# A change to a kernel

A Trainium2 kernel in Tile. Each change is traced through the code before it is run; then its result is given, and at the end why.

## The inputs

From the reference program:

~~~python
D_MODEL = 2048
BATCH = 1
SEQ = 256
DEPTH = 1
FOX_HEADS = 8
FOX_HEAD_DIM = 128
FOX_WIDTH = FOX_HEADS * FOX_HEAD_DIM
NSA_HEADS = 8
NSA_KV_GROUPS = 2
NSA_HPG = NSA_HEADS // NSA_KV_GROUPS
NSA_QK_DIM = 192
NSA_V_DIM = 128
NSA_WIDTH = NSA_HEADS * NSA_V_DIM
CMP_BLOCK = 32
CMP_STRIDE = 16
CMP_HIDDEN = 256
SEL_BLOCK = 64
SEL_TOPK = 16
SEL_LOCAL = 2
FORCE_SCORE = 1.0e4
WINDOW = 512
Q_BLOCK = 128
SEL_Q_CHUNK = 32
KV_K = NSA_KV_GROUPS * NSA_QK_DIM
KV_V = NSA_KV_GROUPS * NSA_V_DIM
D_FF = -(-(8 * D_MODEL) // (3 * 256)) * 256
RMS_EPS = 1e-6
IN_SPLITS = (FOX_WIDTH, FOX_WIDTH, FOX_WIDTH, FOX_HEADS,
             NSA_HEADS * NSA_QK_DIM, KV_K, KV_V, KV_K, KV_V, KV_K, KV_V,
             3 * NSA_HEADS, D_MODEL, D_MODEL)
D_IN = sum(IN_SPLITS)
kernel_name = "hybrid_fox_nsa_gated_parallel_block"
_drawn_inputs = setup_inputs
def setup_inputs(seed: int = 0) -> dict:
    key = jax.random.key(seed)
    ks = jax.random.split(key, 24)
    f32 = jnp.float32
    L = DEPTH
    def nrm(k, shape, fan_in):
        return jax.random.normal(k, shape, f32) * fan_in ** -0.5
    def gain(k, shape):
        return 1.0 + 0.02 * jax.random.normal(k, shape, f32)
    return {
        "x": jax.random.normal(ks[0], (BATCH, SEQ, D_MODEL), f32),
        "norm_attn": gain(ks[1], (L, D_MODEL)),
        "w_in": nrm(ks[2], (L, D_MODEL, D_IN), D_MODEL),
        "fox_f_bias": 3.0 + 0.1 * jax.random.normal(ks[3], (L, FOX_HEADS), f32),
        "fox_q_gain": gain(ks[4], (L, FOX_HEAD_DIM)),
        "fox_k_gain": gain(ks[5], (L, FOX_HEAD_DIM)),
        "nsa_q_gain": gain(ks[6], (L, NSA_QK_DIM)),
        "nsa_kc_gain": gain(ks[7], (L, NSA_QK_DIM)),
        "nsa_ks_gain": gain(ks[8], (L, NSA_QK_DIM)),
        "nsa_kw_gain": gain(ks[9], (L, NSA_QK_DIM)),
        "cmp_pe_k": 0.02 * jax.random.normal(ks[10], (L, CMP_BLOCK, NSA_QK_DIM), f32),
        "cmp_w1_k": nrm(ks[11], (L, CMP_BLOCK * NSA_QK_DIM, CMP_HIDDEN), CMP_BLOCK * NSA_QK_DIM),
        "cmp_w2_k": nrm(ks[12], (L, CMP_HIDDEN, NSA_QK_DIM), CMP_HIDDEN),
        "cmp_pe_v": 0.02 * jax.random.normal(ks[13], (L, CMP_BLOCK, NSA_V_DIM), f32),
        "cmp_w1_v": nrm(ks[14], (L, CMP_BLOCK * NSA_V_DIM, CMP_HIDDEN), CMP_BLOCK * NSA_V_DIM),
        "cmp_w2_v": nrm(ks[15], (L, CMP_HIDDEN, NSA_V_DIM), CMP_HIDDEN),
        "w_up_fox": nrm(ks[16], (L, FOX_WIDTH, D_MODEL), FOX_WIDTH),
        "w_up_nsa": nrm(ks[17], (L, NSA_WIDTH, D_MODEL), NSA_WIDTH),
        "w_out": nrm(ks[18], (L, D_MODEL, D_MODEL), D_MODEL),
        "norm_ffn": gain(ks[19], (L, D_MODEL)),
        "w_ffn_gate": nrm(ks[20], (L, D_MODEL, D_FF), D_MODEL),
        "w_ffn_up": nrm(ks[21], (L, D_MODEL, D_FF), D_MODEL),
        "w_ffn_down": nrm(ks[22], (L, D_FF, D_MODEL), D_FF),
    }
def setup_inputs(seed=0):
    import zlib
    import numpy as np
    out = dict(_drawn_inputs(seed))
    spreads = {}
    factors = {'norm_attn': 6.419,
     'fox_f_bias': 4.567,
     'fox_q_gain': 8.0,
     'fox_k_gain': 8.0,
     'nsa_q_gain': 8.0,
     'nsa_kc_gain': 8.0,
     'nsa_ks_gain': 8.0,
     'nsa_kw_gain': 8.0,
     'cmp_pe_k': 8.0,
     'cmp_pe_v': 43.274,
     'norm_ffn': 4.047}
    for name, (base, spread) in spreads.items():
        noise = np.random.default_rng([zlib.crc32(name.encode()), seed]).standard_normal(out[name].shape)
        drawn = base * np.exp(spread * noise) if base else spread * noise
        out[name] = __import__('jax').numpy.asarray(drawn.astype(out[name].dtype))
    for name, factor in factors.items():
        out[name] = (out[name] * factor).astype(out[name].dtype)
    return out
~~~

## The kernel

This version passes the check below. Parts that the changes do not touch are left out, as marked.

~~~python
from collections import deque
from contextlib import ExitStack
import concourse.bass as bass
import concourse.tile as tile
from concourse import mybir
from concourse.masks import make_identity
from concourse._compat import with_exitstack
F32 = mybir.dt.float32
F32R = mybir.dt.float32r
AF = mybir.ActivationFunctionType
ALU = mybir.AluOpType
AX = mybir.AxisListType
P = 128
D = 2048
KB = D // P
T = 256
NT = T // P
DFF = 5632
EPS = 1e-6
NEG = -1.0e30
FH, FD = 8, 128
NH, DK, DV = 8, 192, 128
NCB, STRIDE, CBLK, CHID = 15, 16, 32, 256
OFF_FQ, OFF_FK, OFF_FV, OFF_FL, OFF_NQ = 0, 1024, 2048, 3072, 3080
OFF_KC, OFF_VC, OFF_KS, OFF_VS, OFF_KW, OFF_VW = 4616, 5000, 5256, 5640, 5896, 6280
OFF_NG, OFF_GA, OFF_GB = 6536, 6560, 8608
RAW_BUFS, SPLIT_BUFS = 6, 5
LOAD_AHEAD, SPLIT_AHEAD = 8, 4
class Chunk:
    def __init__(self, src, nkb, n, mm, pre=None, done=None, need=None):
        self.src, self.nkb, self.n, self.mm = src, nkb, n, mm
        self.pre, self.done, self.need = pre, done, need
        self.raw = self.hi = self.lo = None
class Task:
    def __init__(self, gen):
        self.gen, self.wait, self.over = gen, 0, False
    def step(self):
        try:
            self.wait = next(self.gen) or 1
        except StopIteration:
            self.over = True
@with_exitstack
def hybrid_block(ctx: ExitStack, tc: tile.TileContext, x, norm_attn, w_in, fox_f_bias,
# ... lines 44 to 49 left out
     w_up_fox, w_up_nsa, w_out, norm_ffn, w_ffn_gate, w_ffn_up, w_ffn_down, out) = (
# ... lines 51 to 55 left out
    const = ctx.enter_context(tc.tile_pool(name="const", bufs=1))
    wpool = ctx.enter_context(tc.tile_pool(name="wpool", bufs=1))
    big = ctx.enter_context(tc.tile_pool(name="big", bufs=12))
    work = ctx.enter_context(tc.tile_pool(name="work", bufs=1))
    dram = ctx.enter_context(tc.tile_pool(name="dram", bufs=1, space=bass.MemoryType.DRAM))
    psum = ctx.enter_context(tc.tile_pool(name="psum", bufs=1, space=bass.MemoryType.PSUM))
    ctx.enter_context(tc.manual_schedule())
    uid = [0]
    def nm(s):
        uid[0] += 1
        return f"{s}_{uid[0]}"
    def u8(shape, dt=F32):
        return big.tile(shape, dt, tag="u8", name=nm("u8"), bufs=12)
    def wk(shape, tag, bufs, dt=F32):
        return work.tile(shape, dt, tag=tag, name=nm(tag), bufs=bufs)
    def bank(tag):
        tag = "acc" if tag == "acc" else "m"
        return psum.tile([P, 512], F32, tag=tag, name=nm(tag), bufs=4)
    xin = [u8([P, D]) for _ in range(NT)]
    def load_x(q):
        for t in range(NT):
            nc.sync.dma_start(xin[t][:, q * 512:(q + 1) * 512], x[t * P:(t + 1) * P, q * 512:(q + 1) * 512])
    vna = work.tile([16, P], F32, tag="pt", name="vna", bufs=2)
    nc.scalar.dma_start(vna, norm_attn.rearrange("(k p) -> k p", p=P))
    vec = work.tile([46, P], F32, tag="pt", name="vec", bufs=2)
    nc.vector.memset(vec, 0.0)
    nc.scalar.dma_start(vec[16:32, :], norm_ffn.rearrange("(k p) -> k p", p=P))
    row = lambda a: a.rearrange("(o p) -> o p", o=1)
    nc.scalar.dma_start(vec[32:33, :], row(fox_q_gain))
    nc.scalar.dma_start(vec[33:34, :], row(fox_k_gain))
    for j, g in enumerate((nsa_q_gain, nsa_kc_gain, nsa_ks_gain, nsa_kw_gain)):
        nc.scalar.dma_start(vec[34 + j:35 + j, :], row(g[0:P]))
        nc.scalar.dma_start(vec[38 + j:39 + j, 0:DK - P], row(g[P:DK]))
    pek = work.tile([16, 384], F32, tag="p3", name="pek", bufs=2)
    nc.scalar.dma_start(pek, cmp_pe_k.rearrange("(j i) d -> j (i d)", i=2))
    pev = work.tile([32, P], F32, tag="p3", name="pev", bufs=2)
    nc.scalar.dma_start(pev, cmp_pe_v)
    fbias = const.tile([P, FH], F32, name="fbias")
    nc.scalar.dma_start(fbias, fox_f_bias.partition_broadcast(P))
    ident = const.tile([P, P], F32, name="ident")
    make_identity(nc, ident)
    chunks = []
    tasks = []
    def spawn(gen):
        tk = Task(gen)
        tasks.append(tk)
        return tk
    def finish(tk):
        while not tk.over:
            tk.step()
        if tk in tasks:
            tasks.remove(tk)
    def slot():
        for tk in list(tasks):
            if tk.over:
                continue
            tk.wait -= 1
            if tk.wait <= 0:
                tk.step()
        tasks[:] = [tk for tk in tasks if not tk.over]
    def load(ch):
        ch.raw = wpool.tile([P, 1024], F32, tag="raw", name=nm("raw"), bufs=RAW_BUFS)
        nc.sync.dma_start(ch.raw[:, :ch.nkb * ch.n].rearrange("p (k n) -> p k n", k=ch.nkb),
                          ch.src.rearrange("(k p) n -> p k n", p=P))
    def split(ch):
        m = ch.nkb * ch.n
        hi = wpool.tile([P, 1024], F32R, tag="hi", name=nm("hi"), bufs=SPLIT_BUFS)
        lo = wpool.tile([P, 1024], F32R, tag="lo", name=nm("lo"), bufs=SPLIT_BUFS)
        nc.scalar.activation(hi[:, :m], ch.raw[:, :m], AF.Copy)
        nc.vector.tensor_tensor(lo[:, :m], ch.raw[:, :m], hi[:, :m].bitcast(F32), op=ALU.subtract)
        ch.hi = hi[:, :m].rearrange("p (k n) -> p k n", k=ch.nkb)
        ch.lo = lo[:, :m].rearrange("p (k n) -> p k n", k=ch.nkb)
    def gemm(src, c0, n, nkb, stat, done, need=None, order_last=False):
        accs = []
        res = []
        for kb0 in range(0, nkb, 2):
            first, last = kb0 == 0, kb0 + 2 >= nkb
            def pre(first=first):
                if first:
                    accs.extend(bank("acc") for _ in range(NT))
            def mm(ch, kb0=kb0, first=first, last=last):
                def one(t, j):
                    kb = kb0 + j
                    h, l = stat(kb, t, 0), stat(kb, t, 1)
                    o = accs[t][:, :n]
                    nc.tensor.matmul(o, h, ch.hi[:, j], start=first and j == 0, stop=False)
                    nc.tensor.matmul(o, h, ch.lo[:, j], start=False, stop=False)
                    nc.tensor.matmul(o, l, ch.hi[:, j], start=False, stop=last and j == 1)
                if last:
                    for t in range(NT):
                        for j in range(2):
                            one(t, j)
                else:
                    for j in range(2):
                        for t in range(NT):
                            one(t, j)
            fin = (lambda: done(accs)) if last else None
            nd = (lambda kb0=kb0: need(kb0)) if need else None
            res.append(Chunk(src[kb0 * P:(kb0 + 2) * P, c0:c0 + n], 2, n, mm, pre, fin, nd))
        return res
    vecT = const.tile([P, 46 + 48 + 32], F32, name="vecT")
    VA, VF, VQ, VK, VNA, VNB, VPK, VPV = 0, 16, 32, 33, 34, 38, 46, 94
    base = const.tile([P, 384], F32, name="base")
    maskF = const.tile([P, 384], F32, name="maskF")
    tri = const.tile([P, 256], F32, name="tri")
    slope = [2.0 ** -(h + 1) for h in range(NH)]
    nhalf = const.tile([P, 16], F32, name="nhalf")
    nc.gpsimd.memset(nhalf, -0.5)
    rx = const.tile([P, NT], F32, name="rx")
    rh = const.tile([P, NT], F32, name="rh")
    def constants():
        for o, t, n in ((0, 0, P), (P, 1, T)):
            nc.gpsimd.iota(base[:, o:o + n], pattern=[[1, n]], base=-t * P, channel_multiplier=-1,
                           allow_small_or_imprecise_dtypes=True)
            nc.gpsimd.memset(maskF[:, o:o + n], 0.0)
            for m in (base, maskF):
                nc.gpsimd.affine_select(out=m[:, o:o + n], in_=m[:, o:o + n], pattern=[[-1, n]],
                                        compare_op=ALU.is_ge, fill=NEG, base=t * P, channel_multiplier=1)
        nc.gpsimd.memset(tri, 1.0)
        nc.gpsimd.affine_select(out=tri[:, 0:P], in_=tri[:, 0:P], pattern=[[1, P]],
                                compare_op=ALU.is_ge, fill=0.0, base=0, channel_multiplier=-1)
    tp = bank("tp")
# ... lines 178 to 180 left out
        tp = bank("tp")
# ... lines 182 to 186 left out
    def act_tiles(n):
        return [None] * n
    def stat_of(tiles):
        return lambda kb, t, part: tiles[kb // 4][:, part, kb % 4, t * P:(t + 1) * P]
    def transpose_gain(dst, srcs, q, gcol):
        for half in range(2):
            b = bank("tp")
            for j in range(2):
                for t in range(NT):
                    c = q * 512 + (half * 2 + j) * P
                    nc.tensor.transpose(b[:, (j * 2 + t) * P:(j * 2 + t + 1) * P], srcs[t][:, c:c + P], ident)
            for j in range(2):
                k = half * 2 + j
                g = vecT[:, gcol + q * 4 + k:gcol + q * 4 + k + 1]
                s = b[:, j * 256:(j + 1) * 256]
                nc.scalar.activation(dst[:, 0, k], s, AF.Copy, scale=g)
                nc.vector.scalar_tensor_tensor(dst[:, 1, k], s, g, dst[:, 0, k].bitcast(F32),
                                               op0=ALU.mult, op1=ALU.subtract)
# ... lines 205 to 219 left out
    def row_ssq(dst, src):
        junk = wk([P, 512], "qs", 4)
        nc.scalar.activation(junk[:, :src.shape[-1]], src, AF.Square, accum_out=dst)
    xT = [u8([P, 2, 4, T], F32R) for _ in range(4)]
    def x_norm():
        ss = wk([P, 16], "sm", 12)
        yield 1
        for q in range(4):
            for t in range(NT):
                row_ssq(ss[:, t * 4 + q:t * 4 + q + 1], xin[t][:, q * 512:(q + 1) * 512])
            if q < 3:
                yield 1 if q == 2 else 2
        s2 = wk([P, 16], "sm", 12)
        nc.vector.tensor_reduce(s2[:, :NT], ss[:, :8].rearrange("p (t q) -> p t q", t=NT), axis=AX.X, op=ALU.add)
        rstd_from(rx, s2[:, :NT], D)
        vectors()
        yield 4
        constants()
    spawn(x_norm())
    st = {}
    def head_norm(acc, t, c0, nh, dk, scale):
        ss = wk([P, 16], "sm", 12)
        for j in range(nh):
            junk = wk([P, 512], "qs", 4)
            nc.scalar.activation(junk[:, :dk], acc[:, c0 + j * dk:c0 + (j + 1) * dk], AF.Square,
                                 scale=rx[:, t:t + 1], accum_out=ss[:, j:j + 1])
        r = wk([P, 16], "sm", 12)
        rstd_from(r[:, :nh], ss[:, :nh], dk)
        cf = wk([P, 16], "sm", 12)
        nc.vector.tensor_scalar(cf[:, :nh], r[:, :nh], rx[:, t:t + 1], float(scale), op0=ALU.mult, op1=ALU.mult)
        qs = wk([P, 512], "qs", 4)
        nc.vector.tensor_tensor(qs[:, :nh * dk].rearrange("p (h d) -> p h d", h=nh),
                                acc[:, c0:c0 + nh * dk].rearrange("p (h d) -> p h d", h=nh),
                                cf[:, :nh].unsqueeze(2).to_broadcast([P, nh, dk]), op=ALU.mult)
        return qs
    def fox_qk(accs, dst, h0, scale, gcol):
        qs = [head_norm(accs[t], t, 0, 4, FD, scale) for t in range(NT)]
        yield 2
        for t in range(NT):
            b = bank("tp")
            for j in range(4):
                nc.tensor.transpose(b[:, j * P:(j + 1) * P], qs[t][:, j * P:(j + 1) * P], ident)
            nc.scalar.activation(dst[:, h0:h0 + 4, t * P:(t + 1) * P], b.rearrange("p (h c) -> p h c", h=4),
                                 AF.Copy, scale=vecT[:, gcol:gcol + 1])
            yield 1
    def nsa_qk(accs, c0, nh, scale, gi, dsta, dstb):
        qs = [head_norm(accs[t], t, c0, nh, DK, scale) for t in range(NT)]
        yield 2
        for t in range(NT):
            b = bank("tp")
            for j in range(nh):
                nc.tensor.transpose(b[:, j * P:(j + 1) * P], qs[t][:, j * DK:j * DK + P], ident)
                nc.tensor.transpose(b[:64, (2 + j) * P:(3 + j) * P], qs[t][:, j * DK + P:(j + 1) * DK], ident)
            b3 = b.rearrange("p (h c) -> p h c", h=4)
            nc.scalar.activation(dsta(t), b3[:, :nh], AF.Copy, scale=vecT[:, VNA + gi:VNA + gi + 1])
            nc.vector.tensor_scalar(dstb(t), b3[:64, 2:2 + nh], vecT[:64, VNB + gi:VNB + gi + 1], None, op0=ALU.mult)
            yield 1
    def put(eng, dst, src, t):
        if eng == "a":
            nc.scalar.activation(dst, src, AF.Copy, scale=rx[:, t:t + 1])
        else:
            nc.vector.tensor_scalar(dst, src, rx[:, t:t + 1], None, op0=ALU.mult)
    kTa = const.tile([P, 2, 512], F32, name="kTa")
    kTb = const.tile([64, 2, 512], F32, name="kTb")
    vsw = const.tile([P, NT, 2, 2, DV], F32, name="vsw")
    def kv1(accs):
        tok = st["tok"] = u8([P, NT, 1024])
        for t in range(NT):
            put("a", tok[:, t, 0:512], accs[t], t)
            g3 = accs[t][:, 0:384].rearrange("p (g d) -> p g d", g=2)
            ext = tok[:, t, 640:896].rearrange("p (g d) -> p g d", g=2)
            put("v", ext[:, :, 0:64], g3[:, :, P:DK], t)
            put("v", ext[:, :, 64:P], g3[:, :, 0:64], t)
    def kv2(accs):
        tok = st["tok"]
        for t in range(NT):
            put("v", tok[:, t, 512:640], accs[t][:, 0:P], t)
        spawn(nsa_qk(accs, P, 2, 1.0, 2, lambda t: kTa[:, :, t * P:(t + 1) * P],
                     lambda t: kTb[:, :, t * P:(t + 1) * P]))
        st["xa"] = spawn(build_xa())
    def kv3(accs):
        for t in range(NT):
            put("v", vsw[:, t, 0].rearrange("p g d -> p (g d)"), accs[t][:, 0:256], t)
        spawn(nsa_qk(accs, 256, 1, 1.0, 3, lambda t: kTa[:, 0:1, 256 + t * P:256 + (t + 1) * P],
                     lambda t: kTb[:, 0:1, 256 + t * P:256 + (t + 1) * P]))
    def kv4(accs):
        for t in range(NT):
            put("v", vsw[:, t, 1].rearrange("p g d -> p (g d)"), accs[t][:, DK:DK + 256], t)
        st["gate"] = spawn(nsa_gates([accs[t][:, DK + 256:DK + 280] for t in range(NT)]))
        spawn(nsa_qk(accs, 0, 1, 1.0, 3, lambda t: kTa[:, 1:2, 256 + t * P:256 + (t + 1) * P],
                     lambda t: kTb[:, 1:2, 256 + t * P:256 + (t + 1) * P]))
    gcmp = const.tile([P, NT, NH], F32, name="gcmp")
    gsw = const.tile([P, NH, 4], F32, name="gsw")
    def nsa_gates(srcs):
        e = wk([P, NT, 24], "sg", 2)
        for t in range(NT):
            put("v", e[:, t], srcs[t], t)
        nc.scalar.activation(e, e, AF.Exp, scale=-1.0)
        nc.vector.tensor_scalar(e, e, 1.0, None, op0=ALU.add)
        g = wk([P, NT, 24], "sg", 2)
        nc.vector.reciprocal(g, e)
        g4 = g.rearrange("p t (h c) -> p t h c", c=3)
        nc.vector.tensor_copy(gcmp, g4[:, :, :, 0])
        for j, (t, c) in enumerate(((1, 1), (1, 2), (0, 1), (0, 2))):
            nc.vector.tensor_copy(gsw[:, :, j], g4[:, t, :, c])
        yield 1
    def build_xa():
        tok = st["tok"]
        yield 1
        tT = u8([P, 4, 2, T])
        for y in range(4):
            b = bank("tp")
            for g in range(2):
                for t in range(NT):
                    c = (g * DK, 640 + g * P, g * DK + 64, 384 + g * P)[y]
                    nc.tensor.transpose(b[:, (g * 2 + t) * P:(g * 2 + t + 1) * P], tok[:, t, c:c + P], ident)
            nc.vector.tensor_copy(tT[:, y].rearrange("p g t -> p (g t)"), b)
            yield 1
        xa = st["xa_t"] = []
        for a in range(2):
            raw = wk([P, 8, 3, 30], "p3", 2)
            for g in range(2):
                for y, lo, hi, par in ((0, 0, P, 0), (1, 0, 64, 0), (1, 64, P, 1), (2, 0, P, 1)):
                    src = tT[lo:hi, y, g].rearrange("p (n j i) -> p j n i", j=8, i=2)[:, :, a:a + 15, par]
                    pe = vecT[lo:hi, VPK + 16 * y + 8 * a:VPK + 16 * y + 8 * a + 8]
                    nc.vector.tensor_tensor(raw[lo:hi, :, y, g * 15:(g + 1) * 15], src,
                                            pe.unsqueeze(2).to_broadcast([hi - lo, 8, 15]), op=ALU.add)
            yield 1
            xt = u8([P, 24, 60], F32R)
            r2 = raw.rearrange("p j y n -> p (j y) n")
            nc.scalar.activation(xt[:, :, 0:30], r2, AF.Copy)
            nc.vector.tensor_tensor(xt[:, :, 30:60], r2, xt[:, :, 0:30].bitcast(F32), op=ALU.subtract)
            xa.append(xt)
            yield 1
        xt = u8([P, 32, 60], F32R)
        for a in range(2):
            raw = wk([P, 16, 30], "p3", 2)
            for g in range(2):
                src = tT[:, 3, g].rearrange("p (n i) -> p i n", i=16)[:, :, a:a + 15]
                pe = vecT[:, VPV + 16 * a:VPV + 16 * a + 16]
                nc.vector.tensor_tensor(raw[:, :, g * 15:(g + 1) * 15], src,
                                        pe.unsqueeze(2).to_broadcast([P, 16, 15]), op=ALU.add)
            sl = slice(16 * a, 16 * a + 16)
            nc.scalar.activation(xt[:, sl, 0:30], raw, AF.Copy)
            nc.vector.tensor_tensor(xt[:, sl, 30:60], raw, xt[:, sl, 0:30].bitcast(F32), op=ALU.subtract)
            yield 1
        xa.append(xt)
    cacc = wk([60, 2, CHID], "pt", 2)
    def cmp_chunks():
        res = []
        for which, w1, nkb in ((0, cmp_w1_k, 48), (1, cmp_w1_v, 32)):
            for kb0 in range(0, nkb, 4):
                def mm(ch, which=which, kb0=kb0):
                    xt = st["xa_t"][2] if which else st["xa_t"][kb0 // 24]
                    o = bank("O")[:60, :CHID]
                    for j in range(4):
                        s = xt[:, kb0 + j if which else (kb0 + j) % 24]
                        nc.tensor.matmul(o, s, ch.hi[:, j], start=j == 0, stop=False)
                        nc.tensor.matmul(o, s, ch.lo[:, j], start=False, stop=j == 3)
                    if kb0 == 0:
                        nc.vector.tensor_copy(cacc[:, which], o)
                    else:
                        nc.vector.tensor_tensor(cacc[:, which], o, cacc[:, which], op=ALU.add)
                last = kb0 + 4 == nkb
                fin = (lambda which=which: st.__setitem__(("cmp", which), spawn(cmp_finish(which)))) if last else None
                res.append(Chunk(w1[kb0 * P:(kb0 + 4) * P, :], 4, CHID, mm, None, fin,
                                 lambda: [st["xa"]]))
        return res
    kcTa = const.tile([P, 2, 15], F32, name="kcTa")
    kcTb = const.tile([64, 2, 15], F32, name="kcTb")
    vcg = const.tile([15, 2, DV], F32, name="vcg")
    def cmp_finish(which):
        yield 1
        b = bank("tp")
        for c in range(2):
            nc.tensor.transpose(b[:, c * 60:(c + 1) * 60], cacc[:, which, c * P:(c + 1) * P], ident[:60, :60])
        hs = wk([P, 2, 60], "qs", 4)
        nc.scalar.activation(hs.rearrange("p c n -> p (c n)"), b[:, 0:120], AF.Copy)
        pre = wk([P, 2, 30], "cs", 4)
        nc.vector.tensor_tensor(pre, hs[:, :, 0:30], hs[:, :, 30:60], op=ALU.add)
        e = wk([P, 2, 30], "cs", 4)
        nc.scalar.activation(e, pre, AF.Exp, scale=-1.0)
        nc.vector.tensor_scalar(e, e, 1.0, None, op0=ALU.add)
        rc = wk([P, 2, 30], "cs", 4)
        nc.vector.reciprocal(rc, e)
        hid = wk([P, 2, 30], "cs", 4)
        nc.vector.tensor_tensor(hid, pre, rc, op=ALU.mult)
        w2 = cmp_w2_v if which else cmp_w2_k
        nd = DV if which else DK
        wt = wk([P, 2, DK], "qs", 4)
        nc.scalar.dma_start(wt[:, :, :nd], w2.rearrange("(c p) n -> p c n", p=P))
        yield 2
        if which:
            b = bank("tp")
            for g in range(2):
                for c in range(2):
                    nc.tensor.matmul(b[:15, g * DV:(g + 1) * DV], hid[:, c, g * 15:(g + 1) * 15],
                                     wt[:, c, :DV], start=c == 0, stop=c == 1)
            nc.vector.tensor_copy(vcg.rearrange("p g d -> p (g d)"), b[:15, :2 * DV])
            return
        b = bank("tp")
        for c in range(2):
            nc.tensor.matmul(b[:30, :DK], hid[:, c], wt[:, c], start=c == 0, stop=c == 1)
        ss = wk([P, 16], "sm", 12)
        kn = wk([P, 512], "qs", 4)
# ... lines 425 to 438 left out
    cq = const.tile([P, NT, FH], F32, name="cq")
    def fox_decay(srcs):
# ... lines 441 to 446 left out
        nc.scalar.activation(u, az, AF.Exp, scale=-1.0)
# ... lines 448 to 461 left out
        lf = wk([P, NT, FH], "fd", 8)
        nc.vector.scalar_tensor_tensor(lf, z, 0.0, p, op0=ALU.min, op1=ALU.subtract)
        yield 2
        b = bank("tp")
        nc.tensor.matmul(b[:FH, 0:T], lf[:, 0], tri, start=True, stop=False)
        nc.tensor.matmul(b[:FH, P:T], lf[:, 1], tri[:, 0:P], start=False, stop=True)
        nc.tensor.matmul(b[:, 256:264], tri[:, 0:P], lf[:, 0], start=True, stop=True)
        nc.tensor.matmul(b[:, 264:272], tri[:, P:T], lf[:, 0], start=True, stop=False)
        nc.tensor.matmul(b[:, 264:272], tri[:, 0:P], lf[:, 1], start=False, stop=True)
        nct = wk([FH, T], "qs", 4)
        nc.vector.tensor_scalar(nct, b[:FH, 0:T], -1.0, None, op0=ALU.mult)
        nc.vector.tensor_copy(cq.rearrange("p t h -> p (t h)"), b[:, 256:272])
        cd = dram.tile([FH, T], F32, name="cd")
        nc.scalar.dma_start(cd, nct)
        st["cbc"] = u8([P, FH, T])
        nc.scalar.dma_start(st["cbc"], cd.partition_broadcast(P))
    def softmax_parts(parts, coef):
        n = len(parts)
        mx = wk([P, 4], "mx", 4)
        sm = wk([P, 4], "mx", 4)
        for j, (s, b, o) in enumerate(parts):
            nc.vector.tensor_tensor_reduce(out=o, in0=s, in1=b, scale=-1.0, scalar=3.0e38, op0=ALU.add,
                                           op1=ALU.min, accum_out=mx[:, j:j + 1])
            nc.scalar.activation(o, o, AF.Exp, bias=mx[:, j:j + 1], scale=-1.0, accum_out=sm[:, j:j + 1])
        nc.vector.tensor_scalar(sm[:, :n], sm[:, :n], 1e-30, None, op0=ALU.max)
        rc = wk([P, 4], "mx", 4)
        nc.vector.reciprocal(rc[:, :n], sm[:, :n])
        if coef is not None:
            nc.vector.tensor_tensor(rc[:, :n], rc[:, :n], coef, op=ALU.mult)
        for j, (s, b, o) in enumerate(parts):
            nc.vector.tensor_scalar(o, o, rc[:, j:j + 1], None, op0=ALU.mult)
    def put_oT(dst, h, o):
        nc.scalar.activation(dst[0][:, h], o[:, :T], AF.Copy)
        nc.vector.tensor_tensor(dst[1][:, h], o[:, :T], dst[0][:, h].bitcast(F32), op=ALU.subtract)
    def fox_attention():
        qT, kT, v, cbc = st["fqT"], st["fkT"], st["fv"], st["cbc"]
        oT = st["oTf"] = [u8([P, FH, T], F32R) for _ in range(2)]
        pb, pt = {}, {}
        for s in range(FH + 2):
            h = s - 2
            if h >= 0:
                o = bank("O")
                nc.tensor.matmul(o[:, 0:T], v[:, 0, h * FD:(h + 1) * FD], pt[h][:, 0:T], start=True, stop=False)
                nc.tensor.matmul(o[:, P:T], v[:, 1, h * FD:(h + 1) * FD], pt[h][:, T:384], start=False, stop=True)
                put_oT(oT, h, o)
            h = s - 1
            if 0 <= h < FH:
                b = bank("tp")
                for j in range(3):
                    nc.tensor.transpose(b[:, j * P:(j + 1) * P], pb[h][:, j * P:(j + 1) * P], ident)
                pt[h] = wk([P, 1024], "pt", 2)
                nc.vector.tensor_copy(pt[h][:, 0:384], b[:, 0:384])
            h = s
            if h < FH:
                bf = wk([P, 384], "bias", 1)
                nc.vector.scalar_tensor_tensor(bf[:, 0:P], cbc[:, h, 0:P], cq[:, 0, h:h + 1], maskF[:, 0:P],
                                               op0=ALU.add, op1=ALU.add)
                nc.vector.scalar_tensor_tensor(bf[:, P:384], cbc[:, h], cq[:, 1, h:h + 1], maskF[:, P:384],
                                               op0=ALU.add, op1=ALU.add)
                sc = bank("S")
                nc.tensor.matmul(sc[:, 0:P], qT[:, h, 0:P], kT[:, h, 0:P], start=True, stop=True)
                nc.tensor.matmul(sc[:, P:384], qT[:, h, P:T], kT[:, h, 0:T], start=True, stop=True)
                pb[h] = wk([P, 768], "p3", 2)
                softmax_parts([(sc[:, P:384], bf[:, P:384], pb[h][:, P:384]),
                               (sc[:, 0:P], bf[:, 0:P], pb[h][:, 0:P])], None)
            yield 3
    pc = const.tile([P, NT, NH, NCB], F32, name="pc")
    def nsa_compressed():
        qa, qb = st["nqa"], st["nqb"]
        bc = wk([P, NT, NCB], "bc", 1)
        mk = wk([P, NT, NCB], "bm", 1)
        nc.gpsimd.iota(bc, pattern=[[-P, NT], [STRIDE, NCB]], base=CBLK - 1, channel_multiplier=-1,
                       allow_small_or_imprecise_dtypes=True)
        nc.gpsimd.memset(mk, 1.0)
        nc.gpsimd.affine_select(out=mk, in_=mk, pattern=[[P, NT], [-STRIDE, NCB]], compare_op=ALU.is_ge,
                                fill=0.0, base=-(CBLK - 1), channel_multiplier=1)
        nc.gpsimd.affine_select(out=bc, in_=bc, pattern=[[P, NT], [-STRIDE, NCB]], compare_op=ALU.is_ge,
                                fill=NEG, base=-(CBLK - 1), channel_multiplier=1)
        b = bank("S")
        b4 = b[:, 0:NT * NH * NCB].rearrange("p (t h n) -> p t h n", t=NT, h=NH)
        for t in range(NT):
            for h in range(NH):
                g = h // 4
                nc.tensor.matmul(b4[:, t, h], qa[:, h, t * P:(t + 1) * P], kcTa[:, g], start=True, stop=False)
                nc.tensor.matmul(b4[:, t, h], qb[:, h, t * P:(t + 1) * P], kcTb[:, g], start=False, stop=True)
        for h in range(NH):
            nc.vector.scalar_tensor_tensor(pc[:, :, h], bc, slope[h], b4[:, :, h], op0=ALU.mult, op1=ALU.add)
        yield 1
        mx = wk([P, NT, NH], "fd", 8)
        nc.vector.tensor_reduce(mx, pc, axis=AX.X, op=ALU.max)
        bb = [P, NT, NH, NCB]
        nc.vector.tensor_tensor(pc, pc, mx.unsqueeze(3).to_broadcast(bb), op=ALU.subtract)
        nc.scalar.activation(pc, pc, AF.Exp)
        nc.vector.tensor_tensor(pc, pc, mk.unsqueeze(2).to_broadcast(bb), op=ALU.mult)
        sm = wk([P, NT, NH], "fd", 8)
        nc.vector.tensor_reduce(sm, pc, axis=AX.X, op=ALU.add)
        nc.vector.tensor_scalar(sm, sm, 1e-30, None, op0=ALU.max)
        rc = wk([P, NT, NH], "fd", 8)
        nc.vector.reciprocal(rc, sm)
        nc.vector.tensor_tensor(rc, rc, gcmp, op=ALU.mult)
# ... lines 562 to 567 left out
        pb, pt = {}, {}
# ... lines 569 to 614 left out
    def fox_evac(key, gcol, h0, scale):
        def done(accs):
            if key not in st:
                st[key] = u8([P, FH, T])
            st.setdefault("qk", []).append(spawn(fox_qk(accs, st[key], h0, scale, gcol)))
        return done
    def fv_evac(c0):
        def done(accs):
            if "fv" not in st:
                st["fv"] = u8([P, NT, 1024])
            for t in range(NT):
                put("av"[t], st["fv"][:, t, c0:c0 + 512], accs[t], t)
        return done
    def nq_evac(h0, c0):
        def done(accs):
            if "nqa" not in st:
                st["nqa"] = u8([P, NH, T])
                st["nqb"] = u8([64, NH, T])
            if c0:
                st["decay"] = spawn(fox_decay([accs[t][:, 0:8] for t in range(NT)]))
            st.setdefault("nq", []).append(spawn(nsa_qk(
                accs, c0, 2, DK ** -0.5, 0, lambda t: st["nqa"][:, h0:h0 + 2, t * P:(t + 1) * P],
                lambda t: st["nqb"][:, h0:h0 + 2, t * P:(t + 1) * P])))
        return done
    sx = stat_of(xT)
    def proj(c0, n, done, **kw):
        return gemm(w_in, c0, n, KB, sx, done, **kw)
    def x_part(kb0):
        if kb0 % 4 == 0:
            transpose_gain(xT[kb0 // 4], xin, kb0 // 4, VA)
        return []
    stream = []
    stream += proj(OFF_KC, 512, kv1, need=x_part) + proj(OFF_KC + 512, 512, kv2)
    mid = []
    for i in range(2):
        mid += proj(OFF_FQ + 512 * i, 512, fox_evac("fqT", VQ, 4 * i, FD ** -0.5))
    for i in range(2):
        mid += proj(OFF_FK + 512 * i, 512, fox_evac("fkT", VK, 4 * i, 1.0))
    mid += proj(OFF_FL, 8 + 2 * DK, nq_evac(0, 8))
    for i in range(2):
        mid += proj(OFF_FV + 512 * i, 512, fv_evac(512 * i))
    cq_chunks = deque(cmp_chunks())
    for i, ch in enumerate(mid):
        stream.append(ch)
        if i >= 16 and i % 2 and cq_chunks:
            stream.append(cq_chunks.popleft())
    stream += list(cq_chunks)
    def start_fox(accs_done):
        def done(accs):
            accs_done(accs)
            for tk in st["qk"] + [st["decay"]]:
                finish(tk)
            st["fox"] = spawn(fox_attention())
        return done
    stream[-1].done, prev_done = None, stream[-1].done
    def mid_end():
        if prev_done:
            prev_done()
        for tk in st["qk"] + [st["decay"]]:
            finish(tk)
        st["fox"] = spawn(fox_attention())
    stream[-1].done = mid_end
    stream += proj(OFF_VS, 448, kv3) + proj(OFF_KW + DK, 472, kv4)
    for i in range(1, 4):
        done = nq_evac(2 * i, 0)
        if i == 3:
            def done(accs, f=done):
                f(accs)
                st["nsa_ready"] = True
        stream += proj(OFF_NQ + 384 * i, 384, done)
    ga = []
    def ga_evac(i):
        def done(accs):
            if i == 0:
                ga.extend(u8([P, D]) for _ in range(NT))
                for tk in st["nq"] + [st["gate"], st["cmp", 0], st["cmp", 1], st["fox"]]:
                    finish(tk)
                st["nsa"] = spawn(nsa_attention())
            for t in range(NT):
                put("av"[t], ga[t][:, i * 512:(i + 1) * 512], accs[t], t)
            if i == 3:
                for t in range(NT):
                    nc.scalar.activation(ga[t], ga[t], AF.Sigmoid)
        return done
    for i in range(4):
        stream += proj(OFF_GA + 512 * i, 512, ga_evac(i))
    def up_a_evac(i):
        def done(accs):
            sl = slice(i * 512, (i + 1) * 512)
            for t in range(NT):
                nc.vector.tensor_tensor(ga[t][:, sl], accs[t], ga[t][:, sl], op=ALU.mult)
        return done
    def stat_o(key):
        return lambda kb, t, part: st[key][part][:, kb, t * P:(t + 1) * P]
# ... lines 709 to 713 left out
        def done(accs):
            st["gb"] = []
            for t in range(NT):
                g = wk([P, 512], "qs", 4)
                nc.scalar.activation(g, accs[t], AF.Sigmoid, scale=rx[:, t:t + 1])
                st["gb"].append(g)
        return done
    def merge(i, gb, ms):
        yield 1
        mT[i] = u8([P, 2, 4, T], F32R)
        yield from transpose_plain(mT[i], ms)
    def up_b_evac(i):
        def done(accs):
            ms = []
            for t in range(NT):
                m = st["gb"][t]
                nc.vector.tensor_tensor(m, accs[t], m, op=ALU.mult)
                nc.vector.tensor_tensor(m, m, ga[t][:, i * 512:(i + 1) * 512], op=ALU.add)
                ms.append(m)
            mtask[i] = spawn(merge(i, st["gb"], ms))
        return done
    for i in range(4):
        stream += proj(OFF_GB + 512 * i, 512, gb_evac(i))
        stream += gemm(w_up_nsa, i * 512, 512, 8, stat_o("oTn"), up_b_evac(i),
                       need=lambda kb0: [st["nsa"]])
    hs = []
    hT = [None] * 4
    htask = {}
    hss = const.tile([P, NT, 4], F32, name="hss")
    xre = {}
    def load_xre(i):
        xre[i] = [wk([P, 512], "qs", 4) for _ in range(NT)]
        for t in range(NT):
            nc.scalar.dma_start(xre[i][t], x[t * P:(t + 1) * P, i * 512:(i + 1) * 512])
    def h_tail(i):
        yield 1
        hT[i] = u8([P, 2, 4, T], F32R)
        transpose_gain(hT[i], hs, i, VF)
    def out_evac(i):
        def done(accs):
            if i == 0:
                hs.extend(u8([P, D]) for _ in range(NT))
            sl = slice(i * 512, (i + 1) * 512)
            load_xre(i)
            for t in range(NT):
                nc.vector.tensor_tensor(hs[t][:, sl], accs[t], xre[i][t], op=ALU.add)
                row_ssq(hss[:, t, i:i + 1], hs[t][:, sl])
            if i == 3:
                s2 = wk([P, 16], "sm", 12)
                nc.vector.tensor_reduce(s2[:, :NT], hss, axis=AX.X, op=ALU.add)
                rstd_from(rh, s2[:, :NT], D)
            htask[i] = spawn(h_tail(i))
# ... lines 766 to 772 left out
        def done(accs):
            st["fg"] = []
            for t in range(NT):
                g = wk([P, 512], "qs", 4)
                nc.scalar.activation(g, accs[t], AF.Silu, scale=rh[:, t:t + 1])
                st["fg"].append(g)
        return done
    def hid_tail(f, gs):
        yield 1
        hid[f] = u8([P, 2, 4, T], F32R)
        yield from transpose_plain(hid[f], gs)
    def up_evac(f):
        def done(accs):
            gs = st["fg"]
            for t in range(NT):
                nc.vector.scalar_tensor_tensor(gs[t], accs[t], rh[:, t:t + 1], gs[t], op0=ALU.mult, op1=ALU.mult)
            ftask[f] = spawn(hid_tail(f, gs))
        return done
    def down_evac(i, final):
        def done(accs):
            sl = slice(i * 512, (i + 1) * 512)
            for t in range(NT):
                nc.vector.tensor_tensor(hs[t][:, sl], accs[t], hs[t][:, sl], op=ALU.add)
                if final:
                    nc.sync.dma_start(out[t * P:(t + 1) * P, sl], hs[t][:, sl])
        return done
    sh = stat_of(hT)
    for f0, f1 in ((0, 6), (6, 11)):
        for f in range(f0, f1):
            nd = lambda kb0: [htask[kb0 // 4]]
            stream += gemm(w_ffn_gate, f * 512, 512, KB, sh, gate_evac(f), need=nd)
            stream += gemm(w_ffn_up, f * 512, 512, KB, sh, up_evac(f), need=nd)
        for i in range(4):
            stream += gemm(w_ffn_down[f0 * 512:f1 * 512, :], i * 512, 512, (f1 - f0) * 4,
                           lambda kb, t, part, f0=f0: hid[f0 + kb // 4][:, part, kb % 4, t * P:(t + 1) * P],
                           down_evac(i, f1 == 11), need=lambda kb0, f0=f0: [ftask[f0 + kb0 // 4]])
    nload = nsplit = 0
    for i, ch in enumerate(stream):
        while nload < min(i + LOAD_AHEAD, len(stream)):
            if nload - nsplit >= RAW_BUFS:
                if nsplit <= min(i + SPLIT_AHEAD, len(stream) - 1):
                    split(stream[nsplit])
                    nsplit += 1
                    continue
                break
            if nload < 8 and nload % 2 == 0:
                load_x(nload // 2)
            load(stream[nload])
            nload += 1
        while nsplit <= min(i + SPLIT_AHEAD, len(stream) - 1):
            split(stream[nsplit])
            nsplit += 1
        if ch.need:
            for tk in ch.need():
                finish(tk)
        if ch.pre:
            ch.pre()
        ch.mm(ch)
        if ch.done:
            ch.done()
        ch.raw = ch.hi = ch.lo = None
        slot()
    while tasks:
        slot()
_INS = ["x", "norm_attn", "w_in", "fox_f_bias", "fox_q_gain", "fox_k_gain", "nsa_q_gain", "nsa_kc_gain",
        "nsa_ks_gain", "nsa_kw_gain", "cmp_pe_k", "cmp_w1_k", "cmp_w2_k", "cmp_pe_v", "cmp_w1_v",
        "cmp_w2_v", "w_up_fox", "w_up_nsa", "w_out", "norm_ffn", "w_ffn_gate", "w_ffn_up", "w_ffn_down"]
_OUTS = [((1, 256, 2048), "float32")]
def kernel(**inputs):
# ... lines 842 to 848 left out
    for name in _INS:
        a = _np.ascontiguousarray(inputs[name])
        arrays[f"in_{name}_dram"] = a
        args.append(nc.dram_tensor(f"in_{name}_dram", a.shape, _mybir.dt.from_np(a.dtype), kind="ExternalInput").ap())
    for i, (shape, dtype) in enumerate(_OUTS):
        dt = _mybir.dt.from_np(_np.dtype(dtype))
        args.append(nc.dram_tensor(f"out_{i}_dram", shape, dt, kind="ExternalOutput").ap())
# ... lines 856 to 861 left out
~~~

## The check

Each version is built for the chip and then run in the instruction-level simulator with its race detector on. The run must end, and the outputs must be finite and agree with the reference within bounds. A version can fail by a data race, a semaphore race, a deadlock, NaN or inf, wrong values, a read of memory that it has not written, or a refusal by the build. The simulator fills memory that was never written with NaN and refuses most reads of bytes that still belong to an earlier tile. Tile gives a tile its slot at its first write; tiles of one tag take their slots in the order in which the code first writes them, while other ready work may be reordered; a deadlock over slots is found when the kernel is built.

## Change 1, to the kernel above

~~~diff
--- before.py
+++ after.py
@@ -25,7 +25,7 @@
 OFF_KC, OFF_VC, OFF_KS, OFF_VS, OFF_KW, OFF_VW = 4616, 5000, 5256, 5640, 5896, 6280
 OFF_NG, OFF_GA, OFF_GB = 6536, 6560, 8608
 RAW_BUFS, SPLIT_BUFS = 6, 5
-LOAD_AHEAD, SPLIT_AHEAD = 8, 4
+LOAD_AHEAD, SPLIT_AHEAD = 10, 4
 class Chunk:
     def __init__(self, src, nkb, n, mm, pre=None, done=None, need=None):
         self.src, self.nkb, self.n, self.mm = src, nkb, n, mm
@@ -75,25 +75,28 @@
     def load_x(q):
         for t in range(NT):
             nc.sync.dma_start(xin[t][:, q * 512:(q + 1) * 512], x[t * P:(t + 1) * P, q * 512:(q + 1) * 512])
-    vna = work.tile([16, P], F32, tag="pt", name="vna", bufs=2)
-    nc.scalar.dma_start(vna, norm_attn.rearrange("(k p) -> k p", p=P))
     vec = work.tile([46, P], F32, tag="pt", name="vec", bufs=2)
     nc.vector.memset(vec, 0.0)
-    nc.scalar.dma_start(vec[16:32, :], norm_ffn.rearrange("(k p) -> k p", p=P))
-    row = lambda a: a.rearrange("(o p) -> o p", o=1)
-    nc.scalar.dma_start(vec[32:33, :], row(fox_q_gain))
-    nc.scalar.dma_start(vec[33:34, :], row(fox_k_gain))
-    for j, g in enumerate((nsa_q_gain, nsa_kc_gain, nsa_ks_gain, nsa_kw_gain)):
-        nc.scalar.dma_start(vec[34 + j:35 + j, :], row(g[0:P]))
-        nc.scalar.dma_start(vec[38 + j:39 + j, 0:DK - P], row(g[P:DK]))
     pek = work.tile([16, 384], F32, tag="p3", name="pek", bufs=2)
-    nc.scalar.dma_start(pek, cmp_pe_k.rearrange("(j i) d -> j (i d)", i=2))
     pev = work.tile([32, P], F32, tag="p3", name="pev", bufs=2)
-    nc.scalar.dma_start(pev, cmp_pe_v)
     fbias = const.tile([P, FH], F32, name="fbias")
-    nc.scalar.dma_start(fbias, fox_f_bias.partition_broadcast(P))
+    def load_vectors():
+        nc.sync.dma_start(vec[16:32, :], norm_ffn.rearrange("(k p) -> k p", p=P))
+        row = lambda a: a.rearrange("(o p) -> o p", o=1)
+        nc.sync.dma_start(vec[32:33, :], row(fox_q_gain))
+        nc.sync.dma_start(vec[33:34, :], row(fox_k_gain))
+        for j, g in enumerate((nsa_q_gain, nsa_kc_gain, nsa_ks_gain, nsa_kw_gain)):
+            nc.sync.dma_start(vec[34 + j:35 + j, :], row(g[0:P]))
+            nc.sync.dma_start(vec[38 + j:39 + j, 0:DK - P], row(g[P:DK]))
+        nc.sync.dma_start(pek, cmp_pe_k.rearrange("(j i) d -> j (i d)", i=2))
+        nc.sync.dma_start(pev, cmp_pe_v)
+        nc.sync.dma_start(fbias, fox_f_bias.partition_broadcast(P))
+    vna = work.tile([16, P], F32, tag="pt", name="vna", bufs=2)
+    nc.sync.dma_start(vna, norm_attn.rearrange("(k p) -> k p", p=P))
     ident = const.tile([P, P], F32, name="ident")
     make_identity(nc, ident)
+    warm = wk([P, 16], "sm", 12)
+    nc.scalar.activation(warm[:, 0:1], ident[:, 0:1], AF.Exp)
     chunks = []
     tasks = []
     def spawn(gen):
@@ -254,7 +257,7 @@
         return qs
     def fox_qk(accs, dst, h0, scale, gcol):
         qs = [head_norm(accs[t], t, 0, 4, FD, scale) for t in range(NT)]
-        yield 2
+        yield 3
         for t in range(NT):
             b = bank("tp")
             for j in range(4):
@@ -264,7 +267,7 @@
             yield 1
     def nsa_qk(accs, c0, nh, scale, gi, dsta, dstb):
         qs = [head_norm(accs[t], t, c0, nh, DK, scale) for t in range(NT)]
-        yield 2
+        yield 3
         for t in range(NT):
             b = bank("tp")
             for j in range(nh):
@@ -407,7 +410,7 @@
         w2 = cmp_w2_v if which else cmp_w2_k
         nd = DV if which else DK
         wt = wk([P, 2, DK], "qs", 4)
-        nc.scalar.dma_start(wt[:, :, :nd], w2.rearrange("(c p) n -> p c n", p=P))
+        nc.gpsimd.dma_start(wt[:, :, :nd], w2.rearrange("(c p) n -> p c n", p=P))
         yield 2
         if which:
             b = bank("tp")
@@ -472,9 +475,9 @@
         nc.vector.tensor_scalar(nct, b[:FH, 0:T], -1.0, None, op0=ALU.mult)
         nc.vector.tensor_copy(cq.rearrange("p t h -> p (t h)"), b[:, 256:272])
         cd = dram.tile([FH, T], F32, name="cd")
-        nc.scalar.dma_start(cd, nct)
+        nc.gpsimd.dma_start(cd, nct)
         st["cbc"] = u8([P, FH, T])
-        nc.scalar.dma_start(st["cbc"], cd.partition_broadcast(P))
+        nc.gpsimd.dma_start(st["cbc"], cd.partition_broadcast(P))
     def softmax_parts(parts, coef):
         n = len(parts)
         mx = wk([P, 4], "mx", 4)
@@ -539,11 +542,13 @@
                                 fill=NEG, base=-(CBLK - 1), channel_multiplier=1)
         b = bank("S")
         b4 = b[:, 0:NT * NH * NCB].rearrange("p (t h n) -> p t h n", t=NT, h=NH)
-        for t in range(NT):
-            for h in range(NH):
-                g = h // 4
+        for h in range(NH):
+            g = h // 4
+            for t in range(NT):
                 nc.tensor.matmul(b4[:, t, h], qa[:, h, t * P:(t + 1) * P], kcTa[:, g], start=True, stop=False)
                 nc.tensor.matmul(b4[:, t, h], qb[:, h, t * P:(t + 1) * P], kcTb[:, g], start=False, stop=True)
+            if h % 2:
+                yield 1
         for h in range(NH):
             nc.vector.scalar_tensor_tensor(pc[:, :, h], bc, slope[h], b4[:, :, h], op0=ALU.mult, op1=ALU.add)
         yield 1
@@ -639,49 +644,31 @@
     sx = stat_of(xT)
     def proj(c0, n, done, **kw):
         return gemm(w_in, c0, n, KB, sx, done, **kw)
-    def x_part(kb0):
-        if kb0 % 4 == 0:
-            transpose_gain(xT[kb0 // 4], xin, kb0 // 4, VA)
-        return []
     stream = []
-    stream += proj(OFF_KC, 512, kv1, need=x_part) + proj(OFF_KC + 512, 512, kv2)
+    stream += proj(OFF_KC, 512, kv1) + proj(OFF_KC + 512, 512, kv2)
     mid = []
     for i in range(2):
         mid += proj(OFF_FQ + 512 * i, 512, fox_evac("fqT", VQ, 4 * i, FD ** -0.5))
     for i in range(2):
         mid += proj(OFF_FK + 512 * i, 512, fox_evac("fkT", VK, 4 * i, 1.0))
     mid += proj(OFF_FL, 8 + 2 * DK, nq_evac(0, 8))
-    for i in range(2):
-        mid += proj(OFF_FV + 512 * i, 512, fv_evac(512 * i))
-    cq_chunks = deque(cmp_chunks())
-    for i, ch in enumerate(mid):
-        stream.append(ch)
-        if i >= 16 and i % 2 and cq_chunks:
-            stream.append(cq_chunks.popleft())
-    stream += list(cq_chunks)
-    def start_fox(accs_done):
-        def done(accs):
-            accs_done(accs)
+    tail = proj(OFF_VS, 448, kv3) + proj(OFF_KW + DK, 472, kv4)
+    nq_done = []
+    for i in range(1, 4):
+        tail += proj(OFF_NQ + 384 * i, 384, nq_evac(2 * i, 0))
+    def start_fox(fv_done):
+        def done(accs):
+            fv_done(accs)
             for tk in st["qk"] + [st["decay"]]:
                 finish(tk)
             st["fox"] = spawn(fox_attention())
         return done
-    stream[-1].done, prev_done = None, stream[-1].done
-    def mid_end():
-        if prev_done:
-            prev_done()
-        for tk in st["qk"] + [st["decay"]]:
-            finish(tk)
-        st["fox"] = spawn(fox_attention())
-    stream[-1].done = mid_end
-    stream += proj(OFF_VS, 448, kv3) + proj(OFF_KW + DK, 472, kv4)
-    for i in range(1, 4):
-        done = nq_evac(2 * i, 0)
-        if i == 3:
-            def done(accs, f=done):
-                f(accs)
-                st["nsa_ready"] = True
-        stream += proj(OFF_NQ + 384 * i, 384, done)
+    mid += proj(OFF_FV, 512, fv_evac(0)) + proj(OFF_FV + 512, 512, start_fox(fv_evac(512)))
+    cmps = deque(cmp_chunks())
+    for i, ch in enumerate(mid + tail):
+        stream.append(ch)
+        if i >= 12 and i % 3 == 0 and cmps:
+            stream.append(cmps.popleft())
     ga = []
     def ga_evac(i):
         def done(accs):
@@ -744,7 +731,7 @@
     def load_xre(i):
         xre[i] = [wk([P, 512], "qs", 4) for _ in range(NT)]
         for t in range(NT):
-            nc.scalar.dma_start(xre[i][t], x[t * P:(t + 1) * P, i * 512:(i + 1) * 512])
+            nc.gpsimd.dma_start(xre[i][t], x[t * P:(t + 1) * P, i * 512:(i + 1) * 512])
     def h_tail(i):
         yield 1
         hT[i] = u8([P, 2, 4, T], F32R)
@@ -807,21 +794,29 @@
                            lambda kb, t, part, f0=f0: hid[f0 + kb // 4][:, part, kb % 4, t * P:(t + 1) * P],
                            down_evac(i, f1 == 11), need=lambda kb0, f0=f0: [ftask[f0 + kb0 // 4]])
     nload = nsplit = 0
+    def split_ahead(i):
+        return min(i + SPLIT_AHEAD if i >= 8 else i + 1, len(stream) - 1)
+    def split_next():
+        nonlocal nsplit
+        if nsplit < 8 and nsplit % 2 == 0:
+            transpose_gain(xT[nsplit // 2], xin, nsplit // 2, VA)
+        split(stream[nsplit])
+        nsplit += 1
     for i, ch in enumerate(stream):
         while nload < min(i + LOAD_AHEAD, len(stream)):
             if nload - nsplit >= RAW_BUFS:
-                if nsplit <= min(i + SPLIT_AHEAD, len(stream) - 1):
-                    split(stream[nsplit])
-                    nsplit += 1
+                if nsplit <= split_ahead(i):
+                    split_next()
                     continue
                 break
             if nload < 8 and nload % 2 == 0:
                 load_x(nload // 2)
             load(stream[nload])
             nload += 1
-        while nsplit <= min(i + SPLIT_AHEAD, len(stream) - 1):
-            split(stream[nsplit])
-            nsplit += 1
+            if nload == 8:
+                load_vectors()
+        while nsplit <= split_ahead(i):
+            split_next()
         if ch.need:
             for tk in ch.need():
                 finish(tk)
@@ -831,7 +826,8 @@
         if ch.done:
             ch.done()
         ch.raw = ch.hi = ch.lo = None
-        slot()
+        if ch.nkb == 2:
+            slot()
     while tasks:
         slot()
 _INS = ["x", "norm_attn", "w_in", "fox_f_bias", "fox_q_gain", "fox_k_gain", "nsa_q_gain", "nsa_kc_gain",
~~~

### Trace

1. The hunks, in order.
- `LOAD_AHEAD` 8 to 10.
- Prologue: `vec` is memset first, its row loads with `pek`, `pev`, `fbias` move into `load_vectors` on `nc.sync`, `vna` follows (tags pt, p3). A `warm` Exp writes an "sm" tile.
- `fox_qk`, `nsa_qk`: `yield 3` (tag qs held longer).
- `wt`, `cd`, `cbc`, `xre` DMAs move to `nc.gpsimd`.
- `nsa_compressed`: h outer, a yield after odd h (one m bank, `b`).
- Stream: `x_part` goes. Compression chunks go at `i >= 12 and i % 3 == 0` of `mid + tail`. Fox starts in the done of the second FV projection (tags u8, pt, p3).
- Main loop: `split_ahead`, `split_next` with `transpose_gain`, `load_vectors` at `nload == 8`, and `slot()` only for `ch.nkb == 2`.

2. Loader, i=0. Six loads give nload=6, nsplit=0. `split_ahead(0)` is 1, so split 0 runs, load 6 follows, split 1, load 7, nload=8, `load_vectors()`. Then 8-2=6 and nsplit=2 > 1, so the loop breaks. Are `vec`, `pek`, `pev` filled before `vectors()` reads them? `x_norm` first steps in the slot after chunk 0 and reaches `vectors()` several slots later. The body of `vectors` is left out, but its call stands after every load in code order, so Tile has the dependency.

3. Is `xT[q]` ready before its chunk? `split_next` transposes q = nsplit//2 at nsplit 0, 2, 4, 6. Split 0 is at i=0, split 2 at i=1, split 6 at i=5; chunk 6 is the first to read `xT[3]`. `load_x(k // 2)` precedes load k, and load k precedes split k. This order holds.

4. Split slots. At i=8 nsplit is 9 and `split_ahead` is 12, so chunks 8 to 12 hold hi/lo: five, equal to `SPLIT_BUFS`. Loads there reach 18 once nsplit is 12, six raw tiles. Enough.

5. Smaller operands. The gpsimd DMAs copy F32 to F32 between DRAM and SBUF, which a GpSimd-issued DMA may do; dependencies through `cd` and `st["cbc"]` are tracked by Tile. `warm` reads column 0 of `ident` after `make_identity`. In `nsa_compressed`, each (t, h) group still closes before the next opens, and a yield only falls between closed groups, so the Trainium skill's PSUM page rule about two open groups in one bank is not touched. The rest of nsa_attention is left out.

6. Stream positions. mid is FQ 0-15, FK 16-31, FL 32-39, FV 40-55; tail is 56-95. Twenty compression chunks, k=0..19, follow index i = 12+3k: k=0 at 12, k=11 at 45, k=12 at 48, k=19 at 69. None is lost, since 69 < 96. Each needs `st["xa"]`, spawned by `kv2` before mid starts. So k=0..5 read `xa[0]`, k=6..11 `xa[1]`, k=12..19 `xa[2]`, the last at i=69.

7. Tag "pt", two slots. `cacc` now stays live past 69, while fox writes `pt[h]`. In a fox step `pt[h-1]` is read for the output product before the new `pt` is written, so one slot serves fox beside `cacc`. Tag "qs" at i=71: `wt` plus the two `qs` of `kv4` plus a passing junk tile makes four. That also fits.

8. Tag "u8", twelve slots: does every tile fit when fox begins? Up to FV: at i=47, when `fv` is first written, live are `xT` 4, `xa[2]`, `fqT`, `fkT`, `nqa`, `nqb`, `cbc` if written, `fv`: 11. `xa[1]` ended at 45; `xin`, `tok`, `tT` are gone.

9. Fox. `start_fox` runs at i=55, finishes qk and decay (so `cbc` is written), then spawns fox. s=0 steps in that chunk's own slot, then `yield 3` puts s=1 at i=58 and s=2 at i=61; compression chunks no longer call `slot()`. At s=2, `put_oT(oT, 0, o)` first writes both tiles of `oT = st["oTf"] = [u8(...) for _ in range(2)]`.

10. Live tiles at i=61, each with a reader still to come:
- `xT` 4, read by the remaining projections, GA and GB
- `xa[2]` 1, read by compression chunks after 63, 66, 69
- `fqT`, `fkT` 2, read to s=7
- `fv` 1, read to s=9
- `cbc` 1, read to s=7
- `nqa`, `nqb` 2, read by the NSA branch
That is 11. Adding `oTf` gives 13 against 12. In the old stream fox began after the last compression chunk, with `xa[2]` finished: 10+2 = 12, exactly full.

11. Can a slot free itself? `oTf[0]` takes the twelfth by the ScalarE copy. `oTf[1]` is first written by the VectorE subtract in `put_oT`. The earliest release on the list is `xa[2]`, after the TensorE matmul of k=19 at i=69. The kernel enters `tc.manual_schedule()`, and the traced instructions stand in code order per engine. The blocked subtract stands ahead of all later VectorE work, including the `lo` subtract in `split`. At i=61 splits only reach four stream chunks further, while k=19 lies eleven stream chunks on (62, 63, k17, 64, 65, 66, k18, 67, 68, 69, k19). Its `ch.lo` and the `cacc` adds before it are VectorE work behind the blocked one. The other holders need later fox steps: s=7 for `cbc`, `fqT` and `fkT`, s=9 for `fv`; both lie behind the same instruction. `xT` and `nqa`/`nqb` last longer still. The cycle is closed: `oTf[1]` waits for `xa[2]`, and `xa[2]` waits for VectorE work behind `oTf[1]`.

12. Later places. `ga_evac(0)` finishes fox before `ga` is written: `xT` 4, `nqa`, `nqb`, `oTf` 2, `ga` 2, and NSA outputs would fill twelve again, as before; this is not the problem.

13. Weighing. Loader order, split slots, DMA moves and PSUM grouping hold. The thirteenth live u8 tile at fox step s=2 is fixed by the stream order, not by timing, and is met when slots are assigned at build. The forecast is a slot deadlock, with one doubt: how freely the builder may reorder VectorE work under `manual_schedule`.

Verdict before the run: it deadlocks (chance of passing: 6 in 100).

### Result

The version deadlocked.

~~~text
DeadlockException: Deadlock detected!
Tile u8_495_2269 (needed by I-2458, InstTensorTensor from kernel.py::498) is waiting for a slot of tag 'u8' of pool 'big' (bufs=12); all of that tag's slots are held by u8_150_825, u8_175_883, u8_263_1288, u8_376_1753, u8_377_1754, u8_417_1899, u8_443_2037, u8_494_2268, u8_5_101, u8_6_102, u8_7_103, u8_8_104.
Tile raw_550_2501 (needed by I-2502, InstDMACopy from kernel.py::121) is waiting for a slot of tag 'raw' of pool 'wpool' (bufs=6); all of that tag's slots are held by raw_514_2342, raw_525_2384, raw_528_2402, raw_531_2420, raw_535_2436, raw_547_2483.
If the tiles on a line above must be live at the same time, raise bufs= for their tag or give some of them another tag.
  line 852, in kernel: with _tile.TileContext(nc) as tc:
~~~

## Trying a fix

Steps 10 and 11 found it: `u8_495_2269` is `oTf[1]`, awaited by VectorE subtract I-2458 in `put_oT`; `u8_494_2268` is `oTf[0]`, `u8_5` to `u8_8` are `xT`. The listed twelve include `xa[2]`. The `raw` line follows from it. The last compression chunk must precede fox step 2.

~~~diff
--- before.py
+++ after.py
@@ -668,5 +668,5 @@
     for i, ch in enumerate(mid + tail):
         stream.append(ch)
-        if i >= 12 and i % 3 == 0 and cmps:
+        if i >= 12 and i % 2 == 0 and cmps:
             stream.append(cmps.popleft())
     ga = []
~~~

Twenty compression chunks now follow i = 12, 14, ..., 50, so `xa[2]` ends before fox starts at 55, and step 2 needs ten u8 tiles plus `oTf`: twelve. At 47 there are eleven. `cacc` is read by slot 52, before fox takes `pt`. The new risk is `cmp_finish(0)` near the FL projection at 39: `kn`, two `qs` tiles and a passing one make four. Left-out lines and a fault later in the stream remain the doubt. Chance of passing: 85 in 100.

The patched version passed the check.

The pass confirms the cause: compression ends after mid index 50, and the u8 count at fox step 2 is twelve; no chip ran the patched version. The patch cures the fault and gives up only the wider spread of the compression chunks: they follow every second chunk up to 50 instead of every third up to 69. "must precede fox step 2" is too strong: the message also offers more `bufs` or another tag. The lifetime of `kn` in the forecast rests on left-out lines.

## Why change 1 failed

The rule comes from the message and the code: tiles of one tag that are live together must fit in `bufs`, and under `tc.manual_schedule()` a slot cannot come free when its holder's last reader depends, by engine order or through work on other engines, on the write that waits for it. Before the change, fox was spawned in the done of the last compression chunk, so `xa[2]` had no reader left when `oTf` was first written.

On a chip. The build stops while the instructions are being ordered, so no program exists and nothing reaches a chip.

The trace in hindsight. The forecast was right, and steps 10 and 11 decided it. The twelve listed holders match the count of step 10. The result settles the doubt in step 13: the builder did not move VectorE work past the blocked subtract.

Step 11's code order per engine under `manual_schedule` was a belief about the builder, which the deadlock supports. Step 12's NSA outputs rest on left-out lines. The pass of the patched version shows that, in the patched order, the check finds no second fault in the other hunks. It does not test step 7's sums for `pt` and `qs`, because the patched version moves the compression chunks.

To carry over. When a change reorders work around the start of a task that writes new tiles of a nearly full tag, list every tile still awaiting a reader at that task's first writes, add the new tiles, and compare the count with `bufs`. If it is too high, check whether every release depends on the blocked write, by engine order or through work on other engines.
